# A change to a kernel

A Trainium2 kernel in raw Bass. Each change is traced through the code before it is run; then its result is given, and at the end why.

## The inputs

From the reference program:

~~~python
D_MODEL = 2048
BATCH = 1
SEQ = 256
DEPTH = 1
DEC_BATCH = 1
DEC_SEQ = 256
PAST_LEN = 128
HEAD_DIM = 128
NA_HEADS = 8
GQA_Q_HEADS = 8
GQA_KV_HEADS = 2
GRID_W = 64
NA_ROWS_MAX = 8
NA_COLS = 16
NA_QCOL_BLOCK = 16
NA_KCOL_BLOCK = NA_QCOL_BLOCK + NA_COLS
Q_BLOCK = 128
ROPE_THETA = 10000.0
PLE_DIM = 256
D_FF = -(-8 * D_MODEL // (3 * 256)) * 256
RMS_EPS = 1e-6
NEG_INF = -1e30
NA_WIDTH = NA_HEADS * HEAD_DIM
GQA_Q_WIDTH = GQA_Q_HEADS * HEAD_DIM
GQA_KV_WIDTH = GQA_KV_HEADS * HEAD_DIM
IN_COLS = 3 * NA_WIDTH + GQA_Q_WIDTH + 2 * GQA_KV_WIDTH + 2 * D_MODEL
kernel_name = "hybrid_natten_gqa_sandwich_encoder"
_drawn_inputs = setup_inputs
def setup_inputs(seed: int = 0) -> dict:
    key = jax.random.key(seed)
    ks = jax.random.split(key, 24)
    f32 = jnp.float32
    def w(k, shape, fan_in):
        return jax.random.normal(k, shape, f32) * fan_in ** -0.5
    def gain(k, shape):
        return 1.0 + 0.1 * jax.random.normal(k, shape, f32)
    return {
        "x_prompt": jax.random.normal(ks[0], (BATCH, SEQ, D_MODEL), f32),
        "x_sample": jax.random.normal(ks[1], (DEC_BATCH, DEC_SEQ, D_MODEL), f32),
        "p_prompt": jax.random.normal(ks[2], (DEPTH, BATCH, SEQ, PLE_DIM), f32),
        "p_sample": jax.random.normal(ks[3], (DEPTH, DEC_BATCH, DEC_SEQ, PLE_DIM), f32),
        "g_pre_mix": gain(ks[4], (DEPTH, D_MODEL)),
        "w_in": w(ks[5], (DEPTH, D_MODEL, IN_COLS), D_MODEL),
        "rpb": 0.1 * jax.random.normal(ks[6], (DEPTH, NA_HEADS, 2 * NA_ROWS_MAX - 1, 2 * NA_COLS - 1), f32),
        "g_q": gain(ks[7], (DEPTH, HEAD_DIM)),
        "g_k": gain(ks[8], (DEPTH, HEAD_DIM)),
        "w_branch_a": w(ks[9], (DEPTH, NA_WIDTH, D_MODEL), NA_WIDTH),
        "w_branch_b": w(ks[10], (DEPTH, GQA_Q_WIDTH, D_MODEL), GQA_Q_WIDTH),
        "w_out": w(ks[11], (DEPTH, D_MODEL, D_MODEL), D_MODEL),
        "g_post_mix": gain(ks[12], (DEPTH, D_MODEL)),
        "g_pre_ffn": gain(ks[13], (DEPTH, D_MODEL)),
        "w_ffn_in": w(ks[14], (DEPTH, D_MODEL, 2 * D_FF), D_MODEL),
        "w_ffn_out": w(ks[15], (DEPTH, D_FF, D_MODEL), D_FF),
        "g_post_ffn": gain(ks[16], (DEPTH, D_MODEL)),
        "w_ple": w(ks[17], (DEPTH, PLE_DIM, D_MODEL), PLE_DIM),
        "w_ple_gate": w(ks[18], (DEPTH, D_MODEL, D_MODEL), D_MODEL),
        "g_ple": gain(ks[19], (DEPTH, D_MODEL)),
    }
def setup_inputs(seed=0):
    import zlib
    import numpy as np
    out = dict(_drawn_inputs(seed))
    spreads = {}
    factors = {}
    for name, (base, spread) in spreads.items():
        noise = np.random.default_rng([zlib.crc32(name.encode()), seed]).standard_normal(out[name].shape)
        drawn = base * np.exp(spread * noise) if base else spread * noise
        out[name] = __import__('jax').numpy.asarray(drawn.astype(out[name].dtype))
    for name, factor in factors.items():
        out[name] = (out[name] * factor).astype(out[name].dtype)
    return out
~~~

## The kernel

This version passes the check below. Parts that the changes do not touch are left out, as marked.

~~~python
from contextlib import ExitStack
import numpy as np
import concourse.bass as bass
from concourse import mybir
F32 = mybir.dt.float32
F32R = mybir.dt.float32r
ALU = mybir.AluOpType
ACT = mybir.ActivationFunctionType
AX_X = mybir.AxisListType.X
P = 128
T = 512
GROUPS = 2
S = T // GROUPS
TT = T // P
D = 2048
KT = D // P
DH = 128
HEADS = 8
KV = 2
PER_KV = HEADS // KV
GRID = 64
NA_COLS = 16
NA_ROWS_MAX = 8
DF = 5632
FT = DF // P
CH = 4
CHUNKS = FT // CH
PLE = 256
EPS = 1e-6
SCALE = DH ** -0.5
NEG = -1e30
HALF = 8
PADC = 128
E_ROWS = 6
C_QA, C_KA, C_VA = 0, HEADS * DH, 2 * HEADS * DH
C_QB = 3 * HEADS * DH
C_KB = C_QB + HEADS * DH
C_VB = C_KB + KV * DH
C_GA = C_VB + KV * DH
C_GB = C_GA + D
HEAD_UNITS = 8
GROUP_UNITS = 2 + PER_KV * HEAD_UNITS
N_BRANCH = KV * GROUP_UNITS
N_OUT = N_BRANCH + KT
N_EMBED_A = N_OUT + KT
N_FFN = N_EMBED_A + 1
IN_UNITS = 2 * CH
PRODUCTS = 7
PAIRS = FT - CH
H_SEVEN = 2 * (N_FFN + IN_UNITS)
N_FO = N_FFN + IN_UNITS + PRODUCTS * PAIRS // 2
SKIP = PRODUCTS * PAIRS // 2
FO_CHUNKS = ((0, 12), (12, 12), (24, 12), (36, 8))
N_EMBED_B = N_FO + FT
N_PLE = N_EMBED_B + 1
NORM_FFN_IN = 1 + KV * (1 + PER_KV)
MIX, FFN, PLE_N = range(3)
G_PRE, G_POST, G_FFN, G_PFFN, G_PLE = range(5)
B_SCORE, B_PT, B_NORM, B_MISC = 2, 4, 6, 7
FB = D // T
WIDE_BANKS = (4, 0, 4, 0)
IN_BANKS = (6, 7, 2, 3, 4, 5, 0, 1)
TURN_A_BANKS = (4, 5, 0, 1, 2, 3)
TURN_B_BANKS = (0, 1, 2, 3)
TURN_A_AFTER = (2, 2, 5, 6, 7, 8)
TURN_B_AFTER = (12, 12, 12, 12)
B_H_NORM = 5
D_BANKS = (6, 7) * 8
def plain(n):
    return n - SKIP if isinstance(n, int) and n >= N_FO else n
BLOCK_ENDS = tuple(plain(n) for n in (*(N_OUT + 4 * f + 3 for f in range(FB)), N_EMBED_B - 1,
                                      *(N_PLE + 4 * f + 3 for f in range(FB))))
def out_unit_list():
    return [(c, k0, kn, fb, kq) for c, (k0, kn) in enumerate(FO_CHUNKS) for fb in range(FB) for kq in range(kn // 4)]
OUT_LIST = out_unit_list()
LAG = 5
TURNS_AHEAD = 3
EMBED_BANKS = ((4, 0), (0, 4))
X_SQ_BY_ACT = 12
X_PARTS = ((0, 1), (1, 4), (4, 8), (8, 12), (12, 16))
BIAS_PARTS = HEADS * E_ROWS * GRID // T
PRODUCT_FROM = ((0, 0), (1, None), (3, 0), (0, 1), (2, 2), (4, None), (0, 3))
SUM_AT = {1: 1, 3: 2, 4: 3, 6: 4}
LAST_READ = (1, 5, 1, 3, 4, 6, 7)
# ... lines 85 to 108 left out
def build(nc, xT, x_tok, pT, gains, gain_rows, gains_qk, w_in, rpb, w_branch_a, w_branch_b, w_out, w_ffn_in, w_ffn_out,
          w_ple, w_ple_gate, rope_cos, rope_sin, rope_rot, flip, col_mask, ident, y):
    ctx = ExitStack()
    with ctx:
        KB = 1024
        R_X = 16512
        R_Q = R_X + 64 * KB
        R_O = R_Q + 64 * KB
        R_W = R_O + 32 * KB
        R_S = R_W + 40 * KB
        def at(name, off, shape, dt=F32):
            return nc.alloc_sbuf_tensor_at(name, shape, dt, offset=off)
# ... lines 121 to 222 left out
        bank = ctx.enter_context(nc.psum_tensor("bank", [P, 8, T], F32))
        gate_dram = nc.dram_tensor("gate_dram", [KT, 2, P, T], F32, kind="Internal")
        embed_dram = nc.dram_tensor("embed_dram", [2, P, TT, T], F32, kind="Internal")
        hid_dram = nc.dram_tensor("hid_dram", [FT, P, 2, T], F32, kind="Internal")
        resid_dram = nc.dram_tensor("resid_dram", [P, TT, FB, T], F32, kind="Internal")
        pad_dram = nc.dram_tensor("pad_dram", [HEADS * (2 * NA_ROWS_MAX - 1), PADC], F32, kind="Internal")
        def sem(name):
            return ctx.enter_context(nc.semaphore(name))
        def wait_block(engine, i, t):
            if t < TT - 1:
                engine.wait_ge(block_done, (TT - 1) * i + t + 1)
            else:
                engine.wait_ge(unit_done, BLOCK_ENDS[i] + 1)
# ... lines 236 to 334 left out
        nat_root = sem("nat_root")
        h_ready = sem("h_ready")
        turned_h = sem("turned_h")
        resid_hi_ready = sem("resid_hi_ready")
# ... lines 339 to 374 left out
        def _(sp):
            def fetch(n, half, src, shape=None):
                sp.wait_ge(lo_ready, 2 * n + half + 1)
                dst = w_raw[:, half] if shape is None else w_raw[:, half].rearrange("p s c -> p (s c)").rearrange(
                    "p (k c) -> p k c", k=shape)
                sp.dma_start(dst, src).then_inc(raw_landed[half], 16)
            def fetch_tall(n, view, col):
                for half in range(2):
                    fetch(n, half, view[:, half * HALF:(half + 1) * HALF, bass.ds(col, P)])
# ... lines 384 to 426 left out
            def fetch_wide(n, view, kq, fb):
                for half in range(2):
                    k = 4 * kq + 2 * half
                    fetch(n, half, view[:, k:k + 2, fb * T:(fb + 1) * T], 2)
            def spread_gain(i, dst):
                sp.dma_start(dst[:].rearrange("p f c -> p (f c)"), gain_rows[i:i + 1].to_broadcast([P, D])).then_inc(
                    gain_landed[i], 16)
# ... lines 434 to 443 left out
            def fetch_embed(n, first):
                for half in range(2):
                    fetch(n, half, wp_v[:, :, (first + 4 * half) * P:(first + 4 * half + 4) * P], 2)
            def fetch_in(n, f):
                for i in range(CH):
                    fetch_tall(n + 2 * i, wi_v, f * P + i * P)
                    fetch_tall(n + 2 * i + 1, wi_v, f * P + (DF + i * P))
            def fetch_out(j):
                _, k0, _, fb, kq = OUT_LIST[j]
                for half in range(2):
                    k = k0 + 4 * kq + 2 * half
                    fetch(N_FO + j, half, wf_v[:, k:k + 2, fb * T:(fb + 1) * T], 2)
            def fetch_hidden(c, first, end):
                k0 = FO_CHUNKS[c][0]
                for g in range(first, end):
                    last = k0 + 4 * g + 3
                    for slot in range(2):
                        sp.wait_ge(hid_stored[slot], 16 * ((last - slot) // 2 + 1))
                    dst = (hid_c, hid_d)[c % 2][:, 4 * g:4 * g + 4].bitcast(F32)
                    sp.dma_start(dst, hid_dram.ap()[k0 + 4 * g:k0 + 4 * g + 4].rearrange("k p a t -> p k a t")).then_inc(
                        hid_landed[3 * (c % 2) + g], 16)
            def fetch_four(p, q, kind, view_half, col):
                sp.dma_start(w_four[q % 2][kind], wi_v[:, view_half * HALF:(view_half + 1) * HALF, bass.ds(
                    col, P)]).then_inc(four_landed[q % 2][kind], 16)
            def fetch_pair(p, q, free):
                g_col, u_col = p * P + CH * P, p * P + (DF + CH * P)
                order = (0, 2, 3, 1) if q == 1 and free else (0, 2, 1, 3)
                for kind in order:
                    half, col, last_op = kind % 2, (g_col, g_col, u_col, u_col)[kind], (5, 5, 4, 6)[kind]
                    if free is None:
                        sp.wait_ge(lo_ready, p * PRODUCTS + (H_SEVEN + 3 + last_op - 2 * PRODUCTS))
                    else:
                        free(kind)
                    fetch_four(p, q, kind, half, col)
            fetch_embed(N_EMBED_A, 0)
            for i in range(CH):
                fetch_tall(N_FFN + 2 * i, wi_v, i * P)
                fetch_tall(N_FFN + 2 * i + 1, wi_v, DF + i * P)
                if i == 0:
                    sp.wait_ge(h_ready, TT * FB)
                    spread_gain(3, gain_in)
            def free_first(kind):
                sp.wait_ge(turned_d, 12)
            def free_second(kind):
                sp.wait_ge(nat_d, 4)
                if kind == 3:
                    sp.wait_ge(lo_ready, H_SEVEN + 2)
                if kind == 1:
                    sp.wait_ge(turned_d, 16)
# ... lines 493 to 535 left out
            sp.wait_ge(embed_stored, 32)
            sp.wait_ge(h_ready, TT * FB + 2 * TT)
            for f in range(2):
                sp.dma_start(sums_b[:, :, f], embed_dram.ap()[f]).then_inc(embed_landed, 16)
# ... lines 540 to 548 left out
            def root(q):
                pool.wait_ge(norm_var, q + 1)
                nc.gpsimd.tensor_tensor(rs[:], var[:], minus_half[:], ALU.pow).then_inc(norm_root, 1)
# ... lines 552 to 563 left out
            def root_t(which, t0, t1, count):
                pool.wait_ge(nat_var, count)
                nc.gpsimd.tensor_tensor(rs_t[:, which, t0:t1], var_t[:, which, t0:t1], minus_half[:, t0:t1],
                                        ALU.pow).then_inc(nat_root, 1)
# ... lines 568 to 573 left out
        def _(act):
            def split_hi(n, par, half, free=True):
                act.wait_ge(raw_landed[half], 16 * plain(n) + 16)
                nc.scalar.copy(w_hi[:, 2 * par + half], w_raw[:, half]).then_inc(hi_ready, 1)
            def next_hi(n, par):
                act.wait_ge(unit_done, plain(n) + 1)
                for half in range(2):
                    split_hi(n + 2, par, half)
# ... lines 582 to 589 left out
            def x_hi(k):
                for i, (first, _) in enumerate(X_PARTS):
                    if k == first:
                        act.wait_ge(x_landed[i], 16)
                nc.scalar.activation(act_hi[:, k], x_f[:, k], ACT.Identity,
                                     scale=g_t[:, G_PRE, k:k + 1]).then_inc(x_hi_ready, 1)
# ... lines 596 to 616 left out
            def head_norm_inputs(n, g):
                act.wait_ge(unit_read, n + 2)
                nc.scalar.activation(qk_sq[:], qk_raw[:], ACT.Square).then_inc(qk_sq_ready, 1)
                nc.scalar.activation(qk_hi[:], qk_raw[:], ACT.Identity,
                                     scale=gqk_t[:, g:g + 1]).then_inc(qk_hi_ready, 1)
            def rope_high(e, dst):
                act.wait_ge(rope_done, e + 1)
                nc.scalar.copy(dst[:], rope_c[:]).then_inc(rope_hi_ready, 1)
            def na_high(n, dst):
                act.wait_ge(unit_read, n + 2)
                nc.scalar.copy(dst[:], qkv_f[:]).then_inc(na_hi_ready, 1)
            def exps(ready, value, src, which, scale, done):
                act.wait_ge(ready, value)
                for t in range(TT):
                    ins = nc.scalar.activation(probs[:, t], src[:, t], ACT.Exp, bias=neg_top[:, which, t:t + 1],
                                               scale=scale, accum_out=psum_p[:, which, t:t + 1])
                    ins.then_inc(done, 1)
            def evacuate_pT(ready, value, done):
                act.wait_ge(ready, value)
                for g in range(GROUPS):
                    nc.scalar.copy(probs_T_hi[:, g].rearrange("p a b -> p (a b)"), bank[:, B_PT + g]).then_inc(done, 1)
            def store_gate(n, slot, m, which):
                act.wait_ge(unit_read, n + 2)
                act.dma_start(gate_dram.ap()[bass.ds(m, 1), which].rearrange("m p t -> p (m t)"),
                              gate_out[:, slot]).then_inc(gate_stored[slot], 16)
# ... lines 642 to 694 left out
            def square_sum(src, which, t, fb):
                if which or fb or t:
                    act.wait_ge(squared, (which * FB + fb) * TT + t)
                nc.scalar.activation(junk[:], src, ACT.Square,
                                     accum_out=ssq[:, which, t, fb:fb + 1]).then_inc(squared, 1)
            def square_banks(fb):
                for t in range(TT):
                    act.wait_ge(gained, TT * fb + t + 1)
                    square_sum(bank[:, WIDE_BANKS[fb] + t], MIX, t, fb)
            for fb in range(FB):
                for kq in range(4):
                    n = N_OUT + 4 * fb + kq
                    if kq == 3 and fb == FB - 1:
                        act.wait_ge(p_landed, 16)
                        nc.scalar.copy(p_hi[:], p_f[:]).then_inc(p_hi_ready, 1)
                        square_banks(fb)
                        next_hi(n, n % 2)
                    else:
                        next_hi(n, n % 2)
                        if kq == 3:
                            square_banks(fb)
            def embed_tile(which, part, t):
                nc.scalar.copy(embed[:, part, t], bank[:, EMBED_BANKS[which][part] + t]).then_inc(embed_read, 1)
            def embed_first(which):
                act.wait_ge(embed_half, which + 1)
                for t in range(TT):
                    embed_tile(which, 0, t)
            def high(which, k, banks):
                act.wait_ge(turned_h, which * KT + k + 1)
                src = bank[:, banks[k % len(banks)]]
                if which == 0:
                    nc.scalar.activation(act_hi[:, k], src, ACT.Identity,
                                         scale=g_t[:, G_FFN, k:k + 1]).then_inc(resid_hi_ready, 1)
                else:
                    nc.scalar.copy(act_hi[:, k], src).then_inc(resid_hi_ready, 1)
            def square_h(t):
                act.wait_ge(h_ready, TT * FB)
                if t:
                    act.wait_ge(h_squared, t)
                nc.scalar.activation(sums[:, 0].rearrange("p f c -> p (f c)"),
                                     resid[:, t].rearrange("p f c -> p (f c)"), ACT.Square,
                                     accum_out=ssq_h[:, t:t + 1]).then_inc(h_squared, 1)
            act.wait_ge(gained, TT * FB)
            embed_first(0)
            for k in range(KT):
                high(0, k, TURN_A_BANKS)
                if k == 1:
                    act.wait_ge(unit_done, N_EMBED_A + 1)
                    embed_tile(0, 1, 0)
                if k in (1, 2, 3):
                    embed_tile(0, 1, k)
                if k in (2, 5):
                    split_hi(N_EMBED_A + 2, N_EMBED_A % 2, k // 5)
                if k == 8:
                    act.wait_ge(h_ready, TT * FB)
                    for t in range(TT):
                        act.dma_start(resid_dram.ap()[:, t], resid[:, t]).then_inc(resid_stored, 16)
                if k in (11, 14):
                    square_h(k // 14)
            square_h(2)
            next_hi(N_FFN, N_FFN % 2)
            square_h(3)
            act.wait_ge(embed_read, 2 * TT)
            for f in range(2):
                act.dma_start(embed_dram.ap()[f], embed[:, f]).then_inc(embed_stored, 16)
            def store_hidden(f, slot):
                act.wait_ge(hid_lo_ready, f + 1)
                dst = hid_dram.ap()[f:f + 1] if isinstance(f, int) else hid_dram.ap()[bass.ds(f, 1)]
                act.dma_start(dst.rearrange("k p a t -> p (k a t)"),
                              hid_st[:, slot].rearrange("p a t -> p (a t)").bitcast(F32)).then_inc(hid_stored[slot], 16)
            def d_high(w):
                o, g = divmod(w, 4)
                act.wait_ge(turned_d, w + 1)
                if w == 0:
                    act.wait_ge(embed_stored, 32)
                if w == 6:
                    act.wait_ge(nat_gained, 4)
                dst = act_hi[:, 2 * g:2 * g + 2, S:] if o == 3 else (d1, t2, d2)[o][:, 2 * g:2 * g + 2, 0]
                nc.scalar.copy(dst, bank[:, D_BANKS[w]].rearrange("p (k t) -> p k t", k=2)).then_inc(d_hi_ready, 1)
            def product_high(p, q, j):
                par, (n_sum, kind) = q % 2, PRODUCT_FROM[j]
                if n_sum:
                    act.wait_ge(w_summed, p * 4 + n_sum)
                else:
                    act.wait_ge(four_landed[par][kind], p * 8 + (16 - 8 * par))
                src = w_sum if kind is None else w_four[par][kind]
                nc.scalar.copy(w_hi[:, (H_SEVEN + PRODUCTS * q + j) % 4], src).then_inc(hi_ready, 1)
            for i in range(CH):
                n = N_FFN + 2 * i
                par = n % 2
                if 0 < i < CH - 1:
                    next_hi(n, par)
                elif i:
                    act.wait_ge(unit_done, n + 1)
                    product_high(0, 0, 0)
                    product_high(0, 0, 1)
                if i == 0:
                    next_hi(n + 1, 1 - par)
                if i in (1, 2):
                    for w in range(8 * i - 8, 8 * i - 4):
                        d_high(w)
                act.wait_ge(ffn_read, i + 1)
                nc.scalar.activation(silu[:], silu[:], ACT.Silu).then_inc(silu_ready, 1)
                if i:
                    store_hidden(i - 1, (i - 1) % 2)
                    act.wait_ge(unit_done, n + 2)
                    if i < CH - 1:
                        split_hi(n + 3, 1 - par, 0)
                        split_hi(n + 3, 1 - par, 1)
                    else:
                        product_high(0, 0, 2)
                        product_high(0, 0, 3)
# ... lines 807 to 815 left out
            def seven(p0, first=False, last=False):
                for q in range(4):
                    p = p0 + q
                    f = p0 + (CH + q)
                    for j in range(PRODUCTS):
# ... lines 821 to 823 left out
                        q4, j4 = q + (j + 4) // PRODUCTS, (j + 4) % PRODUCTS
                        if not (last and q4 == 4):
                            product_high(p0 + q4, q4, j4)
                        else:
                            split_hi(N_FO + j4 // 2, (N_FO + j4 // 2) % 2, j4 % 2)
                        if first and q == 0 and j < 4:
                            d_high(12 + j)
                        if j == 3:
# ... lines 832 to 843 left out
            for j, (c, _, _, fb, kq) in enumerate(OUT_LIST):
                n = N_FO + j
                if c == len(FO_CHUNKS) - 1 and kq == 0 and fb:
                    for t in range(TT):
                        act.wait_ge(summed, TT * (fb - 1) + t + 1)
# ... lines 849 to 870 left out
            def sigmoid(fb, t):
                wait_block(act, FB + 1 + fb, t)
                if TT * fb + t >= 2:
                    act.wait_ge(gated_ready, TT * fb + t - 1)
                nc.scalar.activation(sig[:, t % 2], bank[:, WIDE_BANKS[fb] + t], ACT.Sigmoid).then_inc(sig_ready, 1)
            def square_gated(fb, t):
                act.wait_ge(gated_ready, TT * fb + t + 1)
                square_sum(gated[:, t % 2], PLE_N, t, fb)
# ... lines 879 to 890 left out
        def _(dve):
            def split_lo(n, par, half):
                dve.wait_ge(hi_ready, 2 * n + half + 1)
                nc.vector.tensor_tensor(w_lo[:, 2 * par + half], w_raw[:, half],
                                        w_hi[:, 2 * par + half].bitcast(F32), ALU.subtract).then_inc(lo_ready, 1)
            def next_lo(n, par):
                for half in range(2):
                    split_lo(n + 2, par, half)
            def mean_square(q, width, src_bank):
                dve.wait_ge(norm_summed, q + 1)
                nc.vector.tensor_scalar(var[:], bank[:, src_bank, 0:TT], 1.0 / width, EPS, ALU.mult,
                                        ALU.add).then_inc(norm_var, 1)
            def diagonal(q, first=False):
                dve.wait_ge(norm_root, q + 1)
                if not first:
                    dve.wait_ge(norm_spread, q)
                nc.vector.tensor_tensor(diag[:], ident_t[:].unsqueeze(1).to_broadcast([P, TT, P]),
                                        rs[:].unsqueeze(2).to_broadcast([P, TT, P]), ALU.mult).then_inc(norm_diag, 1)
            def evacuate(n, par, dst):
                dve.wait_ge(unit_done, n + 1)
                nc.vector.tensor_tensor(dst, bank[:, par], rstd[:], ALU.mult).then_inc(unit_read, 1)
# ... lines 912 to 915 left out
            def x_lo(k):
                dve.wait_ge(x_hi_ready, k + 1)
                nc.vector.scalar_tensor_tensor(act_lo[:, k], x_f[:, k], g_t[:, G_PRE, k:k + 1],
                                               act_hi[:, k].bitcast(F32), ALU.mult, ALU.subtract).then_inc(x_lo_ready, 1)
# ... lines 920 to 939 left out
            def bias_parts(first, end):
                dve.wait_ge(mask_landed, 32)
                for i in range(first, end):
                    dve.wait_ge(flipped, i + 1)
                    nc.vector.tensor_tensor(
                        bias[:].rearrange("p h e c -> p (h e) c")[:, 8 * i:8 * i + 8],
                        bank[:, B_SCORE + i % 4].rearrange("p (a c) -> p a c", c=GRID),
                        mask_t[:].unsqueeze(1).to_broadcast([P, 8, GRID]), ALU.add).then_inc(bias_read, 1)
# ... lines 948 to 955 left out
            def low_part(e, g):
                dve.wait_ge(qk_hi_ready, e + 1)
                nc.vector.scalar_tensor_tensor(qk_lo[:], qk_raw[:], gqk_t[:, g:g + 1], qk_hi[:].bitcast(F32),
                                               ALU.mult, ALU.subtract).then_inc(qk_lo_ready, 1)
            def na_low(value, hi, lo):
                dve.wait_ge(na_hi_ready, value)
                nc.vector.tensor_tensor(lo[:], qkv_f[:], hi[:].bitcast(F32), ALU.subtract).then_inc(na_lo_ready, 1)
# ... lines 963 to 976 left out
            def low_of_bank(hi_sem, value, lo, hi, b, done):
                dve.wait_ge(hi_sem, value)
                nc.vector.tensor_tensor(lo.rearrange("p a b -> p (a b)"), bank[:, b],
                                        hi.bitcast(F32).rearrange("p a b -> p (a b)"), ALU.subtract).then_inc(done, 1)
            def low_pT(hi_sem, hd, done):
                for g in range(GROUPS):
                    low_of_bank(hi_sem, hd * 2 + (g + 1), probs_T_lo[:, g], probs_T_hi[:, g], B_PT + g, done)
            def normalise(exp_sem, value, which, inv_sem, done):
                dve.wait_ge(exp_sem, value * TT)
                nc.vector.reciprocal(inv_p[:, which], psum_p[:, which]).then_inc(inv_sem, 1)
                dve.wait_ge(inv_sem, value)
                for t in range(TT):
                    nc.vector.tensor_scalar(probs[:, t], probs[:, t], inv_p[:, which, t:t + 1], None,
                                            ALU.mult).then_inc(done, 1)
            def head_low(k):
                dve.wait_ge(head_hi_ready, k + 1)
                nc.vector.tensor_tensor(head_lo[:, k], head_f[:, k], head_hi[:, k].bitcast(F32),
                                        ALU.subtract).then_inc(head_lo_ready, 1)
# ... lines 995 to 1092 left out
                    dve.wait_ge(mix_lo_ready, m + 1)
            def gain(src, which, t, fb, by):
                dst = sums if which == MIX else sums_b
                nc.vector.tensor_tensor(dst[:, t, fb], src, by[:, fb], ALU.mult).then_inc(gained, 1)
            def gain_banks(fb):
                for t in range(TT):
                    wait_block(dve, fb, t)
                    gain(bank[:, WIDE_BANKS[fb] + t], MIX, t, fb, gain_post)
            for fb in range(FB):
                for kq in range(4):
                    n = N_OUT + 4 * fb + kq
                    if kq == 3 and fb == FB - 1:
                        dve.wait_ge(p_hi_ready, 1)
                        nc.vector.tensor_tensor(p_lo[:], p_f[:], p_hi[:].bitcast(F32), ALU.subtract).then_inc(p_lo_ready, 1)
                        gain_banks(fb)
                    else:
                        next_lo(n, n % 2)
                        if kq == 3:
                            dve.wait_ge(gain_landed[MIX], 16)
                            gain_banks(fb)
            def keep_rstd(q, b, times):
                dve.wait_ge(norm_spread, q + 1)
                nc.vector.tensor_copy(rstd[:], bank[:, b]).then_inc(rstd_ready, 1)
                dve.wait_ge(rstd_ready, times)
            def token_var(which, t0, t1, squares, count):
                dve.wait_ge(squared, squares)
                nc.vector.tensor_reduce(ssq_t[:, which, t0:t1], ssq[:, which, t0:t1], AX_X, ALU.add).then_inc(nat_summed, 1)
                dve.wait_ge(nat_summed, count)
                if which == FFN:
                    dve.wait_ge(eps_ready, 1)
                    nc.vector.scalar_tensor_tensor(var_t[:, which, t0:t1], ssq_t[:, which, t0:t1], 1.0 / D,
                                                   eps_h[:, t0:t1], ALU.mult, ALU.add).then_inc(nat_var, 1)
                else:
                    nc.vector.tensor_scalar(var_t[:, which, t0:t1], ssq_t[:, which, t0:t1], 1.0 / D, EPS, ALU.mult,
                                            ALU.add).then_inc(nat_var, 1)
            def add_resid(which, t, fb, done):
                r, s = (resid, sums) if which == MIX else (resid_b, sums_b)
                nc.vector.scalar_tensor_tensor(r[:, t, fb], s[:, t, fb], rs_t[:, which, t:t + 1],
                                               r[:, t, fb], ALU.mult, ALU.add).then_inc(done, 1)
            def low(which, k, banks):
                dve.wait_ge(resid_hi_ready, which * KT + k + 1)
                src = bank[:, banks[k % len(banks)]]
                if which == 0:
                    nc.vector.scalar_tensor_tensor(act_lo[:, k], src, g_t[:, G_FFN, k:k + 1],
                                                   act_hi[:, k].bitcast(F32), ALU.mult,
                                                   ALU.subtract).then_inc(resid_lo_ready, 1)
                else:
                    nc.vector.tensor_tensor(act_lo[:, k], src, act_hi[:, k].bitcast(F32),
                                            ALU.subtract).then_inc(resid_lo_ready, 1)
            def residual(which, banks, splits):
                token_var(which, 0, TT, TT * FB * (which + 1), which + 1)
                dve.wait_ge(gained, TT * FB * (which + 1))
                dve.wait_ge(nat_root, which + 1)
                for i in range(2 * TT):
                    add_resid(which, i % TT, i // TT, h_ready)
                for k in range(KT):
                    low(which, k, banks)
                    if k < 2 * TT:
                        add_resid(which, k % TT, 2 + k // TT, h_ready)
                    if k in splits:
                        n, half = splits[k]
                        if half is None:
                            next_lo(n - 2, n % 2)
                        else:
                            split_lo(n, n % 2, half)
            dve.wait_ge(resid_landed, 16 * TT)
            next_lo(N_EMBED_A - 1, (N_EMBED_A - 1) % 2)
            residual(0, TURN_A_BANKS, {3: (N_EMBED_A + 2, 0), 6: (N_EMBED_A + 2, 1)})
            def quarter(th, kh):
                return resid[:, 2 * th:2 * th + 2, 2 * kh:2 * kh + 2].rearrange("p t f c -> p t (f c)")
            def gain_quarter(th, kh, count):
                dve.wait_ge(resid_stored, 16 * TT)
                dve.wait_ge(gain_landed[3], 16)
                dve.wait_ge(turned_h, KT)
                row = gain_in[:, 2 * kh:2 * kh + 2].rearrange("p f c -> p (f c)").unsqueeze(1).to_broadcast([P, 2, 2 * T])
                nc.vector.tensor_tensor(quarter(th, kh), quarter(th, kh), row, ALU.mult).then_inc(nat_gained, 1)
            next_lo(N_FFN, N_FFN % 2)
            dve.wait_ge(h_squared, TT)
            nc.vector.tensor_scalar(var[:], ssq_h[:], 1.0 / D, EPS, ALU.mult, ALU.add).then_inc(norm_var, 1)
            dve.wait_ge(norm_var, NORM_FFN_IN + 1)
            nc.vector.tensor_scalar(eps_h[:], var[:], EPS, None, ALU.mult).then_inc(eps_ready, 1)
            diagonal(NORM_FFN_IN)
            next_lo(N_FFN + 1, (N_FFN + 1) % 2)
            gain_quarter(0, 0, 1)
            keep_rstd(NORM_FFN_IN, B_H_NORM, 2)
            def product_low(p, q, j):
                par, (_, kind) = q % 2, PRODUCT_FROM[j]
                src = w_sum if kind is None else w_four[par][kind]
                slot = (H_SEVEN + PRODUCTS * q + j) % 4
                dve.wait_ge(hi_ready, p * PRODUCTS + (H_SEVEN + j + 1))
                nc.vector.tensor_tensor(w_lo[:, slot], src, w_hi[:, slot].bitcast(F32), ALU.subtract).then_inc(lo_ready, 1)
            def weight_sum(p, q, i):
                par = q % 2
                a11, a12, a21, a22 = w_four[par]
                landed = p * 8 + (16 - 8 * par)
                low_before = p * PRODUCTS + (H_SEVEN + 3)
                if i == 1:
                    dve.wait_ge(lo_ready, low_before - 2)
                    dve.wait_ge(four_landed[par][2], landed)
                    dve.wait_ge(four_landed[par][3], landed)
                    dst, x, y = w_sum, a21, a22
                elif i == 2:
                    dve.wait_ge(four_landed[par][0], landed)
                    dst, x, y = a21, a21, a11
                elif i == 3:
                    dve.wait_ge(lo_ready, low_before)
                    dve.wait_ge(w_summed, p * 4 + 2)
                    dst, x, y = a11, w_sum, a11
                else:
                    dve.wait_ge(lo_ready, low_before + 1)
                    dve.wait_ge(w_summed, p * 4 + 3)
                    dve.wait_ge(four_landed[par][1], landed)
# ... lines 1205 to 1221 left out
            def d_low(w):
                o, g = divmod(w, 4)
                dve.wait_ge(d_hi_ready, w + 1)
                if o == 3:
                    lo, hi = act_lo[:, 2 * g:2 * g + 2, S:], act_hi[:, 2 * g:2 * g + 2, S:]
                else:
                    lo, hi = ((d1, t2, d2)[o][:, 2 * g:2 * g + 2, part] for part in (1, 0))
                nc.vector.tensor_tensor(lo, bank[:, D_BANKS[w]].rearrange("p (k t) -> p k t", k=2),
                                        hi.bitcast(F32), ALU.subtract).then_inc(d_lo_ready, 1)
# ... lines 1231 to 1288 left out
            def seven(p0, first=False, last=False):
                for q in range(4):
                    p = p0 + q
                    f = p0 + (CH + q)
                    def product(j):
                        return bank[:, j, 0:S]
                    def combine(i, dst, x, y):
                        return nc.vector.tensor_tensor(dst, x, y, ALU.add).then_inc(combined, 1)
                    def combined_before(i):
                        dve.wait_ge(combined, p * PRODUCTS + i)
                    for j in range(PRODUCTS):
# ... lines 1300 to 1325 left out
                        q4, j4 = q + (j + 4) // PRODUCTS, (j + 4) % PRODUCTS
                        if not (last and q4 == 4):
                            product_low(p0 + q4, q4, j4)
                        else:
                            split_lo(N_FO + j4 // 2, (N_FO + j4 // 2) % 2, j4 % 2)
                        if first and q == 0 and j < 4:
                            d_low(12 + j)
                        if j == 1 and not (first and q == 0):
                            dve.wait_ge(hid_hi_ready, f)
                            nc.vector.tensor_tensor(hid_st[:, (q + 1) % 2, 1], gu[:].rearrange("p a t -> p (a t)"),
                                                    hid_st[:, (q + 1) % 2, 0].bitcast(F32),
                                                    ALU.subtract).then_inc(hid_lo_ready, 1)
                        if j in SUM_AT and not (last and q == 3):
                            weight_sum(p0 + (q + 1), q + 1, SUM_AT[j])
            seven(0, first=True)
# ... lines 1341 to 1346 left out
            def add_block(c, fb, t):
                src = bank[:, 4 * (fb % 2) + t]
                if c == 0:
                    return nc.vector.tensor_copy(sums_b[:, t, fb], src)
                return nc.vector.tensor_tensor(sums_b[:, t, fb], sums_b[:, t, fb], src, ALU.add)
            def gain_ffn_block(t, fb):
                dve.wait_ge(squared, TT * FB + TT * fb + t + 1)
                gain(sums_b[:, t, fb], FFN, t, fb, gain_ffn)
            for j, (c, _, kn, fb, kq) in enumerate(OUT_LIST):
                n = N_FO + j
                ends = kq == kn // 4 - 1
                if ends and c == len(FO_CHUNKS) - 1:
                    dve.wait_ge(gain_landed[FFN], 16)
                    for t in range(TT):
# ... lines 1361 to 1365 left out
                        add_block(c, fb, t).then_inc(summed, 1)
                        if fb == FB - 1 and t:
                            gain_ffn_block(t - 1, fb)
                    if fb < FB - 1:
# ... lines 1370 to 1394 left out
            def gate_block(fb, t):
                i = TT * fb + t
                dve.wait_ge(sig_ready, i + 1)
                if i >= 2:
                    dve.wait_ge(squared, 2 * TT * FB + i - 1)
                    dve.wait_ge(gained, 2 * TT * FB + i - 1)
                e = sums_b[:, t, fb] if fb < 2 else embed[:, fb - 2, t]
                nc.vector.tensor_tensor(gated[:, t % 2], sig[:, t % 2], e, ALU.mult).then_inc(gated_ready, 1)
                dve.wait_ge(gated_ready, i + 1)
                gain(gated[:, t % 2], PLE_N, t, fb, gain_ple)
            for fb in range(FB):
# ... lines 1406 to 1409 left out
                for t in range(TT):
                    gate_block(fb, t)
                    if fb == FB - 1 and t:
                        token_var(PLE_N, t - 1, t, 2 * TT * FB + TT * fb + t, 2 + t)
                    if fb == FB - 1 and t > 1:
                        dve.wait_ge(nat_root, 2 + t - 1)
                        for f in range(FB):
                            add_resid(PLE_N, t - 2, f, y_ready)
            token_var(PLE_N, TT - 1, TT, 3 * TT * FB, 2 + TT)
            dve.wait_ge(gained, 3 * TT * FB)
            for t in (TT - 2, TT - 1):
                dve.wait_ge(nat_root, 2 + t + 1)
                for f in range(FB):
                    add_resid(PLE_N, t, f, y_ready)
        @block.tensor
        def _(pe):
            def unit(n, par, terms, fillers=0, gate=None, hooks=None, free=True,
# ... lines 1427 to 1429 left out
                for idx, (b, hi, lo, start, stop) in enumerate(terms):
                    half, sub = divmod(idx, HALF)
                    slot = 2 * par + half
                    if hooks and idx in hooks:
                        hooks[idx]()
                    if sub == 0:
# ... lines 1436 to 1440 left out
                    last = nc.tensor.matmul(bank[:, b], w_lo[:, slot, sub], hi, start=False, stop=stop)
                    if half_sem is not None and idx == HALF - 1:
                        last.then_inc(half_sem, 1)
                last.then_inc(unit_done, 1)
            def tall(b):
                return [(b, act_hi[:, k], act_lo[:, k], k == 0, k == KT - 1) for k in range(KT)]
            def sum_tokens(src, b):
                for t in range(TT):
                    last = nc.tensor.matmul(bank[:, b, t:t + 1], src[:, t * P:(t + 1) * P], ones[:, 0:1],
                                            start=True, stop=True)
                last.then_inc(norm_summed, 1)
            def spread(q, b):
                pe.wait_ge(norm_diag, q + 1)
                nc.tensor.matmul(bank[:, b], ones[:], diag[:].rearrange("p a b -> p (a b)"), start=True,
                                 stop=True).then_inc(norm_spread, 1)
            def turn_values(src, b, done):
                for t in range(TT):
                    last = nc.tensor.transpose(bank[:, b, t * P:(t + 1) * P], src[:, t * P:(t + 1) * P], ident_t[:])
                last.then_inc(done, 1)
            def turn_probs(done):
                for g in range(GROUPS):
                    for kc in range(2):
                        for qi in range(2):
                            last = nc.tensor.transpose(bank[:, B_PT + g, kc * S + qi * P:kc * S + (qi + 1) * P],
                                                       probs[:, 2 * g + qi, kc * P:(kc + 1) * P], ident_t[:])
                last.then_inc(done, 1)
            def score(q_parts, k_parts, done):
                for g in range(GROUPS):
                    for qi in range(2):
                        t = 2 * g + qi
                        out = bank[:, B_SCORE + g, qi * S:(qi + 1) * S]
                        high, low = (q[:, t * P:(t + 1) * P] for q in q_parts)
                        keys_high, keys_low = (k[:, g * S:(g + 1) * S] for k in k_parts)
                        nc.tensor.matmul(out, high, keys_high, start=True, stop=False)
                        nc.tensor.matmul(out, high, keys_low, start=False, stop=False)
                        last = nc.tensor.matmul(out, low, keys_high, start=False, stop=True)
                last.then_inc(done, 1)
            def values(v_hi, v_lo, done):
                for g in range(GROUPS):
                    out = bank[:, B_MISC, g * S:(g + 1) * S]
                    for kc in range(2):
                        t = 2 * g + kc
                        nc.tensor.matmul(out, v_hi[:, t], probs_T_hi[:, g, kc], start=kc == 0, stop=False)
                        nc.tensor.matmul(out, v_hi[:, t], probs_T_lo[:, g, kc], start=False, stop=False)
                        last = nc.tensor.matmul(out, v_lo[:, t], probs_T_hi[:, g, kc], start=False, stop=kc == 1)
                last.then_inc(done, 1)
            def sum_and_rotate(e):
                pe.wait_ge(qk_sq_ready, e + 1)
                sum_tokens(qk_sq, B_NORM)
                pe.wait_ge(qk_lo_ready, e + 1)
                nc.tensor.matmul(bank[:, B_MISC], rot_t[:], qk_hi[:], start=True, stop=False)
                nc.tensor.matmul(bank[:, B_MISC], rot_t[:], qk_lo[:], start=False, stop=True).then_inc(qk_rotated, 1)
            def flip_bias(first, end):
                flat = bias_flipped[:].rearrange("p h e c -> p (h e c)")
                for i in range(first, end):
                    nc.tensor.matmul(bank[:, B_SCORE + i % 4], flip_t[:], flat[:, i * T:(i + 1) * T], start=True,
                                     stop=True).then_inc(flipped, 1)
            def sum_x():
                pe.wait_ge(ones_set, 2)
                pe.wait_ge(x_sq_added, 5)
                sum_tokens(sq_sum, B_NORM)
            def turn_group_values(j):
                pe.wait_ge(unit_read, j * GROUP_UNITS + 3)
                turn_values(qkv_f, B_PT, vb_turned)
            def head(j, r, first=False):
# ... lines 1506 to 1508 left out
                hd = r + j * PER_KV
                if first and j == 0:
                    unit(n, 0, tall(0), hooks={5: lambda: sum_and_rotate(e0), 13: lambda: spread(e0 + 1, B_NORM)})
                    pe.wait_ge(bias_read, 4)
# ... lines 1513 to 1563 left out
            def branch(slot):
                return [(2 * slot + k // HEADS, head_hi[:, k], head_lo[:, k], k % HEADS == 0,
                         k % HEADS == HEADS - 1) for k in range(KT)]
            def first_branch(k):
                pe.wait_ge(head_lo_ready, k + 1)
                if k == HEADS:
                    pe.wait_ge(unit_read, N_BRANCH + 1)
# ... lines 1571 to 1575 left out
            def wide_matmuls(b, hi, lo, slot, sub, start, stop):
                high = w_hi[:, slot].rearrange("p s c -> p (s c)")[:, sub * T:(sub + 1) * T]
                low = w_lo[:, slot].rearrange("p s c -> p (s c)")[:, sub * T:(sub + 1) * T]
                nc.tensor.matmul(bank[:, b], hi, high, start=start, stop=False)
                nc.tensor.matmul(bank[:, b], hi, low, start=False, stop=False)
                return nc.tensor.matmul(bank[:, b], lo, high, start=False, stop=stop)
            def tokens(src, k, t):
                return src[:, k, t * P:(t + 1) * P]
            def end_block(last, t):
                last.then_inc(block_done if t < TT - 1 else unit_done, 1)
            def wide_unit(n, base, kq, gate=None, before=None, free=None):
                par = n % 2
                if kq < 3 or gate:
                    for i in range(4):
# ... lines 1590 to 1596 left out
                        for t in range(TT):
                            if free and k == 0:
                                free(t)
                            last = wide_matmuls(base + t, tokens(act_hi, k, t), tokens(act_lo, k, t), 2 * par + i // 2,
                                                i % 2, k == 0, k == KT - 1)
                            if k == KT - 1:
                                end_block(last, t)
                    if kq < 3:
                        last.then_inc(unit_done, 1)
                else:
                    pe.wait_ge(lo_ready, 2 * n + 4)
                    for t in range(TT):
                        for i in range(4):
                            k = 4 * kq + i
                            last = wide_matmuls(base + t, tokens(act_hi, k, t), tokens(act_lo, k, t), 2 * par + i // 2,
                                                i % 2, False, k == KT - 1)
                        end_block(last, t)
            for fb in range(FB):
                if fb == 1:
                    pe.wait_ge(unit_read, N_OUT + 1)
                if fb > 1:
                    pe.wait_ge(squared, TT * (fb - 1))
                for kq in range(4):
                    wide_unit(N_OUT + 4 * fb + kq, WIDE_BANKS[fb], kq,
                              gate=(lambda k: pe.wait_ge(mix_lo_ready, k + 1)) if fb == 0 else None)
            def embed_unit(n, halves, turns):
                for half, (base, free) in enumerate(halves):
                    pe.wait_ge(lo_ready, 2 * n + half + 3)
                    free()
                    for k in range(2):
                        for t in range(TT):
                            if half and TT * k + t in turns:
                                turns[TT * k + t]()
                            last = wide_matmuls(base + t, tokens(p_hi, k, t), tokens(p_lo, k, t), 2 * (n % 2) + half, k,
                                                k == 0, k == 1)
                    last.then_inc(unit_done if half else embed_half, 1)
            def turn(which, k, banks, embedded):
                pe.wait_ge(h_ready, TT * FB * which + TT * (k // 4) + TT)
                if k >= len(banks):
                    pe.wait_ge(resid_lo_ready, which * KT + k - len(banks) + 1)
                else:
                    pe.wait_ge(embed_read, embedded[k])
                for t in range(TT):
                    last = nc.tensor.transpose(bank[:, banks[k % len(banks)], t * P:(t + 1) * P],
                                               (resid, resid_b)[which][:, t, k // 4, (k % 4) * P:(k % 4 + 1) * P], ident_t[:])
                last.then_inc(turned_h, 1)
            def banks_read(count):
                pe.wait_ge(squared, count)
            pe.wait_ge(p_lo_ready, 1)
            embed_unit(N_EMBED_A, ((4, lambda: banks_read(3 * TT)), (0, lambda: banks_read(4 * TT))),
                       {6: lambda: turn(0, 0, TURN_A_BANKS, TURN_A_AFTER), 7: lambda: turn(0, 1, TURN_A_BANKS, TURN_A_AFTER)})
            def pair(n, banks):
                turned = 2
                for k in range(KT + LAG):
                    while turned < KT and turned <= k + (1 if k < 2 else TURNS_AHEAD):
                        turn(0, turned, TURN_A_BANKS, TURN_A_AFTER)
                        turned += 1
                    for u, idx in ((0, k), (1, k - LAG)):
                        if not 0 <= idx < KT:
                            continue
                        half, sub = divmod(idx, HALF)
                        slot = 2 * ((n + u) % 2) + half
                        b = banks[u]
                        if sub == 0:
                            pe.wait_ge(lo_ready, 2 * (n + u) + half + 3)
                        if u == 0:
                            pe.wait_ge(resid_lo_ready, k + 1)
                        nc.tensor.matmul(bank[:, b], w_hi[:, slot, sub], act_hi[:, idx], start=idx == 0, stop=False)
                        nc.tensor.matmul(bank[:, b], w_hi[:, slot, sub], act_lo[:, idx], start=False, stop=False)
                        last = nc.tensor.matmul(bank[:, b], w_lo[:, slot, sub], act_hi[:, idx], start=False,
                                                stop=idx == KT - 1)
                        if idx == KT - 1:
                            last.then_inc(unit_done, 1)
            pair(N_FFN, IN_BANKS)
            def turn_d(w):
                o, g = divmod(w, 4)
                th, kh = ((0, 0), (1, 1), (1, 0), (0, 1))[o]
                pe.wait_ge(nat_d, (1, 3, 2, 4)[o])
                if w > 1:
                    pe.wait_ge(d_lo_ready, w - 1)
                if w < 2:
                    pe.wait_ge(hid_ready, 1)
                for kk in range(2):
                    k = 2 * g + kk
                    for tt in range(2):
                        col = kk * S + tt * P
                        last = nc.tensor.transpose(bank[:, D_BANKS[w], col:col + P],
                                                   resid[:, 2 * th + tt, 2 * kh + k // 4, (k % 4) * P:(k % 4 + 1) * P],
                                                   ident_t[:])
                last.then_inc(turned_d, 1)
            def turning(first, at):
                return {idx: (lambda w=first + i: turn_d(w)) for i, idx in enumerate(at)}
            unit(N_FFN + 2, (N_FFN + 2) % 2, tall(IN_BANKS[2]), free=False,
                 hooks={HALF: lambda: spread(NORM_FFN_IN, B_H_NORM)})
            unit(N_FFN + 3, (N_FFN + 3) % 2, tall(IN_BANKS[3]), free=False, hooks=turning(0, (6, 9, 12, 15)))
            unit(N_FFN + 4, (N_FFN + 4) % 2, tall(IN_BANKS[4]), free=False, hooks=turning(4, (5, 8, 11, 14)))
            pe.wait_ge(rstd_ready, 2)
            unit(N_FFN + 5, (N_FFN + 5) % 2, tall(IN_BANKS[5]), free=False, hooks=turning(8, (3, 6, 9, 12)))
            unit(N_FFN + 6, (N_FFN + 6) % 2, tall(IN_BANKS[6]), free=False)
            unit(N_FFN + 7, (N_FFN + 7) % 2, tall(IN_BANKS[7]), free=False)
            def moving(j, k):
                if j in (1, 2, 4):
                    tile = {1: d1, 2: t2, 4: d2}[j]
                    return tile[:, k, 0], tile[:, k, 1]
                kk, ts = {0: (k, slice(0, S)), 3: (HALF + k, slice(0, S)), 5: (HALF + k, slice(S, T)),
                          6: (k, slice(S, T))}[j]
                return act_hi[:, kk, ts], act_lo[:, kk, ts]
            def seven(p0, first=False):
                for q in range(4):
                    p = p0 + q
                    for j in range(PRODUCTS):
                        if first and q == 0:
                            if 0 < j < 5:
                                turn_d(11 + j)
# ... lines 1711 to 1746 left out
                def product(i, t):
                    k = 4 * kq + i
                    return wide_matmuls(base + t, tokens(src[:, :, 0], k, t), tokens(src[:, :, 1], k, t),
                                        2 * par + i // 2, i % 2, k == 0, k == kn - 1)
# ... lines 1751 to 1767 left out
            def turn_ahead(k):
                if k + ahead < KT:
                    turn(1, k + ahead, TURN_B_BANKS, TURN_B_AFTER)
# ... lines 1771 to 1780 left out
def kernel(x_prompt, x_sample, p_prompt, p_sample, g_pre_mix, w_in, rpb, g_q, g_k, w_branch_a, w_branch_b,
# ... lines 1782 to 1784 left out
    def lay(a):
        return np.ascontiguousarray(a)
    def column(g):
        return np.asarray(g)[0].reshape(KT, P).T
# ... lines 1789 to 1807 left out
    aps = {name: nc.dram_tensor(name, a.shape, mybir.dt.from_np(a.dtype), kind="ExternalInput").ap()
           for name, a in feeds.items()}
    aps["y"] = nc.dram_tensor("y", (T, D), F32, kind="ExternalOutput").ap()
# ... lines 1811 to 1814 left out
~~~

## The check

Each version is built for the chip and then run in the instruction-level simulator with its race detector on. The run must end, and the outputs must be finite and agree with the reference within bounds. A version can fail by a data race, a semaphore race, a deadlock, NaN or inf, wrong values, a read of memory that it has not written, or a refusal by the build. The simulator fills memory that was never written with NaN and refuses most reads of bytes that still belong to an earlier tile.

## Change 1, to the kernel above

~~~diff
--- before.py
+++ after.py
@@ -1143,12 +1143,14 @@
                 token_var(which, 0, TT, TT * FB * (which + 1), which + 1)
                 dve.wait_ge(gained, TT * FB * (which + 1))
                 dve.wait_ge(nat_root, which + 1)
-                for i in range(2 * TT):
+                early = 6
+                for i in range(early):
                     add_resid(which, i % TT, i // TT, h_ready)
                 for k in range(KT):
                     low(which, k, banks)
-                    if k < 2 * TT:
-                        add_resid(which, k % TT, 2 + k // TT, h_ready)
+                    i = early + k
+                    if i < FB * TT:
+                        add_resid(which, i % TT, i // TT, h_ready)
                     if k in splits:
                         n, half = splits[k]
                         if half is None:
@@ -1648,7 +1650,7 @@
             def pair(n, banks):
                 turned = 2
                 for k in range(KT + LAG):
-                    while turned < KT and turned <= k + (1 if k < 2 else TURNS_AHEAD):
+                    while turned < KT and turned <= k + (1 if k < 4 else TURNS_AHEAD):
                         turn(0, turned, TURN_A_BANKS, TURN_A_AFTER)
                         turned += 1
                     for u, idx in ((0, k), (1, k - LAG)):
~~~

### Trace

1. The diff, hunk by hunk.
- Hunk 1, VectorE `residual`: the `add_resid` calls before the `k` loop go from 8 to 6. The other 10 are issued one per trip with `i = 6 + k`. It touches `resid`/`resid_b`, `sums`/`sums_b`, `rs_t`, and the position of each `h_ready` increment relative to `low` (`resid_hi_ready`, `resid_lo_ready`). It applies to every caller of `residual`.
- Hunk 2, TensorE `pair`: the look-ahead stays 1 for `k < 4` instead of `k < 2`. It touches the position of `turn(0, ...)` and its waits on `h_ready`, `embed_read`, `resid_lo_ready`, and the banks `TURN_A_BANKS`.

2. The new VectorE order. The sequence of (t, fb) is unchanged: `i % TT, i // TT` for i = 0..15, so the `h_ready` total stays 16 per call. Only the positions move.
- Before `low(which, 0)`: 6 increments (fb 0 complete, fb 1 for t = 0, 1).
- After `low(k)`: the count is 7 + k, up to k = 9, where i = 15 and the count is 16.
- Count 8 needs `low(1)`, count 12 needs `low(5)`, count 16 needs `low(9)`. Before the change, 8 needed no `low`, 12 needed `low(3)`, 16 needed `low(7)`.

3. What `turn` needs: `pe.wait_ge(h_ready, TT * FB * which + TT * (k // 4) + TT)`. For which = 0, turns 0-3 need 4, turns 4-7 need 8, turns 8-11 need 12, turns 12-15 need 16. `low(j)` waits `resid_hi_ready >= j + 1`, from `high(0, j)`, which waits `turned_h >= j + 1`. So turn 4 needs turn 1, turn 8 needs turn 5, turn 12 needs turn 9. All are earlier turns, so TensorE closes no cycle on itself.

4. `pair` by hand. k=0: turned ≤ 1, none. k=1: turn 2. k=2: turn 3. k=3: turn 4. k=4: turned ≤ 7, turns 5, 6, 7. k=5: turn 8. k=9: turn 12. k=12: turn 15. Each trip waits `resid_lo_ready >= k + 1`, needing turn k, which was issued earlier. Bank reuse: turn 6 waits `resid_lo_ready >= 1`, turn 7 `>= 2`, turn 15 `>= 10`; all are met by earlier lows. Turn 5 waits `embed_read >= 8`, given by `embed_tile(0, 1, 3)` after `high(0, 3)`, which needs only turn 3.

5. Does a ScalarE wait inside the `high` loop stand in front of a `low` that `h_ready` now depends on? The loop holds:
`if k == 8:` / `act.wait_ge(h_ready, TT * FB)`, placed after `high(0, 8, ...)` and before `high(0, 9, ...)`. `TT * FB` = 16.
- Passing code: count 16 came from the add after `low(0, 7)`, which needs `high(0, 7)`, already issued. The wait was met.
- New code: count 16 comes from `add_resid` with i = 15, at k = 9, issued after `low(0, 9)`.
- `low(0, 9)` begins with `dve.wait_ge(resid_hi_ready, which * KT + k + 1)` = 10.
- The tenth `resid_hi_ready` increment belongs to `high(0, 9)`, which sits behind the ScalarE wait for 16.
- The Trainium skill, "PSUM — Partial Sum Buffer", states that the ScalarE and VectorE queues are strict FIFO, so neither engine can run past its wait.
- When ScalarE reaches the wait, `h_ready` can be at most 7 + 8 = 15 (after `low(0, 8)`). In the printed lines `h_ready` is incremented only through `add_resid(..., h_ready)` in `residual`; the other `add_resid` calls pass `y_ready`.
ScalarE waits for 16, VectorE waits for `resid_hi_ready` 10, which stays at 9. The cycle holds on every schedule.

6. Is that point reached without an earlier fault? The moved adds read `sums` and `rs_t` behind the unchanged `dve.wait_ge(gained, ...)` and `dve.wait_ge(nat_root, which + 1)`. The transposes of `resid[:, t, k // 4]` still wait for the count that covers their whole fb block. The splits at k = 3 and 6 wait on `hi_ready` from `split_hi` at ScalarE k = 2 and 5, both before the stall. The weight fetches feeding them lie partly in left-out lines.

7. Others caught by the stall: the sync queue's `sp.wait_ge(h_ready, TT * FB)` in the `i == 0` trip, and turn 12 on TensorE at k = 9, both waiting for 16.

8. The second call, which = 1, with four `TURN_B_BANKS`: its call site, `ahead` and the ScalarE loop are left out. Execution stops before it in any case.

9. Weighing. Hunk 2 only delays turns and is sound by step 4. Hunk 1 moves the sixteenth `h_ready` increment behind `low(0, 9)`, while ScalarE demands 16 before `high(0, 9)`. No race or bad read shows ahead of that point in the printed lines. The forecast is a deadlock between ScalarE and VectorE in the first `residual`, with `h_ready` stuck at 15.

Verdict before the run: it deadlocks (chance of passing: 2 in 100).

### Result

The version deadlocked.

~~~text
DeadlockException: Deadlock detected!
simulate(): machine quiescent with 23 timeline(s) still parked — deadlock:
  core 0 I-1278: parked on SemWait { wait: SyncWait { sync_type: semaphore, id: 130, ant_name: Some("norm_var"), wait_mode: sem_ge_imm, wait_value: Some(12), wait_reg: None }, receive_overhead_ns: 35 }
  core 0 I-2024: parked on SemWait { wait: SyncWait { sync_type: semaphore, id: 217, ant_name: Some("h_ready"), wait_mode: sem_ge_imm, wait_value: Some(16), wait_reg: None }, receive_overhead_ns: 4 }
  core 0 I-4151: parked on SemWait { wait: SyncWait { sync_type: semaphore, id: 219, ant_name: Some("resid_hi_ready"), wait_mode: sem_ge_imm, wait_value: Some(10), wait_reg: None }, receive_overhead_ns: 7 }
[cut]
~~~

## Trying a fix

Step 5 of the trace found this fault. The wait for `h_ready` 16 is one it names, and `resid_hi_ready` 10 is VectorE's `low(0, 9)`. The store's wait must follow `high(0, 9)`; `norm_var` 12 is downstream. Moving it keeps the change's six early adds.

~~~diff
--- before.py
+++ after.py
@@ -746,5 +746,5 @@
                 if k in (2, 5):
                     split_hi(N_EMBED_A + 2, N_EMBED_A % 2, k // 5)
-                if k == 8:
+                if k == 9:
                     act.wait_ge(h_ready, TT * FB)
                     for t in range(TT):
~~~

ScalarE now issues `high(0, 9)` before it waits, so `low(0, 9)` and the sixteenth add can run. Turn 9 is issued at trip 6 of `pair`, so TensorE's own wait for 16 before turn 12 closes no cycle. The `resid` store still waits for all adds, and `gain_quarter` for the store. The main risk is the second `residual` call, whose ScalarE loop and turn look-ahead are left out and may rest on eight early adds. Chance of passing: 88 in 100.

The patched version passed the check.

The run confirms that the check passes with the store's wait behind `high(0, 9)` and both hunks kept; the patched version was not run on a chip. The patch cures the cycle and gives up one trip of room: the `resid` stores are issued after `high(0, 9)`. The forecast's worry about the second `residual` was a guess at left-out lines, and the pass does not bear it out. Neither hunk was tested alone.

## Why change 1 failed

The rule comes from the code: an engine's wait must not precede, in its own queue, an instruction that the awaited count depends on. The passing kernel kept it because `low(0, 7)` was the last call ahead of the sixteenth increment, and its `high(0, 7)` stood before the wait. A chip would hang too: the Trainium skill, "Debugging Trainium Hangs", names unsatisfiable semaphore waits as a cause.

The trace in hindsight. Step 5 decided it and holds. Step 6 rested partly on left-out weight fetches and said so; the run ended in the deadlock with no earlier fault reported. Step 8 left the which = 1 call open; the patched version keeps `early = 6` and the `k < 4` look-ahead and passes, so in the simulator that call completes and step 4's finding on hunk 2 holds beside hunk 1.

To carry over. When increments of a counting semaphore are moved to later trips of an interleaved loop, list every wait on that semaphore on all engines, and check that the trip giving the awaited count does not itself need an instruction issued behind that wait.
